# A change to a kernel

A Trainium2 kernel in raw Bass. Each change is traced through the code before it is run; then its result is given, and at the end why.

## The inputs

From the reference program:

~~~python
D_MODEL = 1024
BATCH = 1
SEQ = 256
DEPTH = 2
N_MIXERS = 2
N_SELF_HEADS = 12
N_MEM_HEADS = 4
HEAD_DIM = 64
SELF_WIDTH = N_SELF_HEADS * HEAD_DIM
MEM_WIDTH = N_MEM_HEADS * HEAD_DIM
MIX_WIDTH = SELF_WIDTH + MEM_WIDTH
N_MEM = 256
D_FF = -(-8 * D_MODEL // (3 * 256)) * 256
FOX_Q_BLOCK = 128
MOBA_BLOCK = 256
MOBA_TOPK = 3
MOBA_Q_CHUNK = 32
N_FOX_LAYERS = (DEPTH + 1) // 2
N_MOBA_LAYERS = DEPTH // 2
FOX_PROJ = 3 * SELF_WIDTH + N_SELF_HEADS + MEM_WIDTH
MOBA_PROJ = 3 * SELF_WIDTH + MEM_WIDTH
NEG = -1e30
RMS_EPS = 1e-6
DEPTH_2 = 1
MLA_HEADS = 16
MLA_Q_RANK = 256
MLA_KV_RANK = 256
MLA_NOPE_DIM = 64
MLA_ROPE_DIM = 32
MLA_QK_DIM = MLA_NOPE_DIM + MLA_ROPE_DIM
MLA_V_DIM = D_MODEL // MLA_HEADS
ROPE_THETA = 10000.0
DIFF_HEADS = 8
DIFF_QK_DIM = 64
DIFF_V_DIM = D_MODEL // DIFF_HEADS
N_EXPERTS = 16
CAPACITY_FACTOR = 2
EXPERT_FF = 2 * D_MODEL
Q_BLOCK = 128
EPS = 1e-6
IN_WIDTH = sum(IN_COLS)
_drawn_inputs = setup_inputs
def setup_inputs(seed=0):
    out = dict(first_inputs(seed))
    for name, value in second_inputs(seed + 1).items():
        if name != "x":
            out[name + "_2"] = value
    return out
def setup_inputs(seed=0):
    import zlib
    import numpy as np
    out = dict(_drawn_inputs(seed))
    spreads = {}
    factors = {'norm_mem': 8.0,
     'attn_norm_w_2': 3.377,
     'b_gate_2': 8.0,
     'mla_q_norm_w_2': 8.0,
     'mla_kv_norm_w_2': 8.0,
     'mla_q_hnorm_w_2': 8.0,
     'mla_k_hnorm_w_2': 8.0,
     'diff_q_hnorm_w_2': 6.173,
     'diff_k_hnorm_w_2': 5.092,
     'diff_subln_w_2': 5.149,
     'ffn_norm_w_2': 4.511}
    for name, (base, spread) in spreads.items():
        noise = np.random.default_rng([zlib.crc32(name.encode()), seed]).standard_normal(out[name].shape)
        drawn = base * np.exp(spread * noise) if base else spread * noise
        out[name] = __import__('jax').numpy.asarray(drawn.astype(out[name].dtype))
    for name, factor in factors.items():
        out[name] = (out[name] * factor).astype(out[name].dtype)
    return out
~~~

## The kernel

This version passes the check below. Parts that the changes do not touch are left out, as marked.

~~~python
import math
from contextlib import ExitStack
import numpy as np
import concourse.bass as bass
from concourse import mybir
F32 = mybir.dt.float32
F32R = mybir.dt.float32r
BF16 = mybir.dt.bfloat16
I32 = mybir.dt.int32
ALU = mybir.AluOpType
ACT = mybir.ActivationFunctionType
X = mybir.AxisListType.X
P = 128
S = 256
NT = S // P
D = 1024
KD = D // P
# ... lines 18 to 23 left out
MLA_H, MLA_QK, MLA_NOPE, MLA_ROPE = 16, 96, 64, 32
# ... lines 25 to 27 left out
NE = 16
CAP = 2 * S // NE
# ... lines 30 to 35 left out
UNIT = 256
FFN_STEPS = FF // UNIT
EU = 12
ESLOTS = 10
EW = 4096
ROW = {"mix0": 0, "mix1": 8, "mem0": 16, "mem1": 24, "ffn0": 32, "ffn1": 40, "attn": 48,
       "ffn2": 56, "bgate": 64, "mlaq": 80, "mlakv": 82, "subln": 84}
NROWS = 85
def build(nc, x, mem, norm_mix, norm_mem, norm_ffn, norm_final, w_in_fox, b_fgate, w_in_moba,
# ... lines 45 to 48 left out
    with ctx:
        def sb(name, shape, dt=F32):
            return ctx.enter_context(nc.sbuf_tensor(name, shape, dt))
        def sem(name):
            return ctx.enter_context(nc.semaphore(name))
        bank = [ctx.enter_context(nc.psum_tensor(f"bank{i}", [P, 512], F32)) for i in range(8)]
        def b2(i):
            return bank[i][:, :].rearrange("p (a n) -> p a n", a=2)
        def shared(name, shape, dt1, name2, shape2, dt2, of=None):
            with nc.sbuf_tensor(name, shape, dt1) as one:
                pass
            return one, (of or ctx).enter_context(nc.sbuf_tensor(name2, shape2, dt2))
        ARENA = 16384
        with ExitStack() as front:
            def fsb(name, shape, dt=F32):
                return front.enter_context(nc.sbuf_tensor(name, shape, dt))
# ... lines 65 to 68 left out
            s_sb = fsb("s_sb", [P, 4, S])
            p_sb = fsb("p_sb", [P, 4, S])
            pT_sb = fsb("pT_sb", [P, 2, 2, S])
            sel, bias_sb = shared("sel", [P, NT, NE, CAP], F32R, "bias_sb", [P, 4, S], F32, front)
        ew = sb("ew", [P, ESLOTS, EW])
        h = sb("h", [P, NT, D])
        tok_r, tok = shared("tok_r", [P, NT, D], F32R, "tok", [P, NT, D], F32)
# ... lines 76 to 78 left out
        xeT = sb("xeT", [P, KD, NE * CAP])
        hidH, gate_lo = shared("hidH", [P, 4, S], F32R, "gate_lo", [P, 4, S], F32)
        hidL, gate_hi = shared("hidL", [P, 4, S], F32R, "gate_hi", [P, 4, S], F32)
        zeros = sb("zeros", [P, 512], BF16)
        cols = sb("cols", [P, NROWS])
        ident = sb("ident", [P, P])
        tri = sb("tri", [P, P])
        ss = sb("ss", [P, 64])
        rms = sb("rms", [P, 64])
        rstd = sb("rstd", [P, 64])
        nmax = sb("nmax", [P, 32])
        rsum = sb("rsum", [P, 32])
        rinv = sb("rinv", [P, 32])
        eps_col = sb("eps_col", [P, 1])
        table_in = sb("table_in", [P, 16], BF16)
        bf = sb("bf", [NSELF, 1])
        ones_e = sb("ones_e", [NE, S])
        Ft = sb("Ft", [P, NT, NSELF])
        pos_i = sb("pos_i", [P, NT], I32)
        pos_f = sb("pos_f", [P, NT])
        ifreq = sb("ifreq", [P, HALF])
        ang = sb("ang", [P, 3, NT, HALF])
        cs = sb("cs", [P, 2, NT, HALF])
# ... lines 102 to 108 stand in the diff
        keyt = sb("keyt", [P, NT, NE])
        ecols = sb("ecols", [P, KD])
        def view(off, *dims, split=False):
            n = int(np.prod(dims))
            assert off + n <= ARENA, (off, n)
            a = (arena_r if split else arena)[:, off:off + n]
# ... lines 115 to 142 left out
        kr = view(7168, NT, MLA_ROPE)
# ... lines 144 to 162 left out
            return (gate_lo, gate_hi)[b // 2][:, 2 * (b % 2):2 * (b % 2) + 2, :]
        sg = tok[:, 0, 0:512]
        hid = tok[:, 0, 512:1024]
        hT = tok[:, 1, 0:512].rearrange("p (m n) -> p m n", m=4)
        y_sb = tok[:, 1, 512:768]
        pg = gate_lo[:, 0:2, :].rearrange("p t (q c) -> p t q c", c=CAP)[:, :, 0:4, :]
# ... lines 169 to 174 stand in the diff
            return pT_sb[:, t, 0, 0:P]
        full = [sem(f"full{i}") for i in range(RING)]
        e_full = [sem(f"e_full{i}") for i in range(ESLOTS)]
        w_hi = sem("w_hi")
        w_split = sem("w_split")
        w_used = sem("w_used")
        e_used = sem("e_used")
# ... lines 182 to 196 left out
        gb_u = units(4)
        diff_u = units(12)
        wout2_u = units(4)
        NU = number[0]
        def slot(n):
            return n % RING
# ... lines 203 to 212 stand in the diff
        small_in = sem("small_in")
        wfin_in = sem("wfin_in")
        N_SMALL = 15
        cols_t, cols_ok = sem("cols_t"), sem("cols_ok")
        NORMS = ["mem", "mix0", "ffn0", "mix1", "ffn1", "attn", "ffn2"]
        nrm = {k: sem(f"norm_{k}") for k in ("sq", "sum", "rms", "rstd", "diag", "tr", "act", "dve")}
        fin = {k: sem(f"fin_{k}") for k in ("sq", "sum", "rms", "rstd", "out")}
        ADDS = {"sq": 2 * NT, "sum": 1, "rms": 1, "rstd": 1, "diag": NT, "tr": 4, "act": KD, "dve": KD}
        tok_hi, tok_lo = sem("tok_hi"), sem("tok_lo")
        rows0 = sem("rows0")
        def norm_at(name, k, v):
            before = NORMS.index(name) - (k == "dve")
# ... lines 225 to 232 stand in the diff
        att_adds = {k: 32 for k in ("min", "exp")}
        att_adds.update({k: 16 for k in ("score", "tr", "pT", "pv")})
        att_adds.update(bias=48, rinv=4, o=4, oT=4, oTa=4, oTd=4)
        att_base = {n: {k: i * v for k, v in att_adds.items()} for i, n in enumerate(ATTS)}
        att_base["dif"]["bias"] = 2 * att_adds["bias"]
        ang_step = sem("ang_step")
        dif_w, dif_mix = sem("dif_w"), sem("dif_mix")
        wo_add = [sem(f"wo_add{L}") for L in range(3)]
        sg_ok = [sem(f"sg_ok{L}") for L in range(2)]
        hid_f = [sem(f"hid_f{L}") for L in range(2)]
        hidH_ok = [sem(f"hidH_ok{L}") for L in range(2)]
        hid_ok = [sem(f"hid_ok{L}") for L in range(2)]
        ffn_out = [sem(f"ffn_out{L}") for L in range(2)]
        c_ev, c_sq, c_rms, c_rstd, c_hat, c_tr, cT_ok, kr_mm, kr_ok = (sem(n) for n in (
            "c_ev", "c_sq", "c_rms", "c_rstd", "c_hat", "c_tr", "cT_ok", "kr_mm", "kr_ok"))
        cTh, gb_ok, sub_ok = sem("cTh"), sem("gb_ok"), sem("sub_ok")
        quad_ev, kkr, hn_sq, hn_ss, hn_rms, hn_rinv, hn_mul = (sem(n) for n in (
            "quad_ev", "kkr", "hn_sq", "hn_ss", "hn_rms", "hn_rinv", "hn_mul"))
        rope_ok, qk_tr, qk_ev = sem("rope_ok"), sem("qk_tr"), sem("qk_ev")
        tab_v, tab_s, hcol_ok, lam_s, lam_ok = (sem(n) for n in (
            "tab_v", "tab_s", "hcol_ok", "lam_s", "lam_ok"))
        mTH, mTL, posr_in, posr_ok = sem("mTH"), sem("mTL"), sem("posr_in"), sem("posr_ok")
        gate_ev, mg_ok, dproj_ev = sem("gate_ev"), sem("mg_ok"), sem("dproj_ev")
        dn_sq, dn_ss, dn_rms, dn_rinv, dn_mul, dqk_tr, dqk_ev = (sem(n) for n in (
            "dn_sq", "dn_ss", "dn_rms", "dn_rinv", "dn_mul", "dqk_tr", "dqk_ev"))
        sn_sq, sn_ss, sn_rms, sn_rinv, sn_mul, absd_ok = (sem(n) for n in (
# ... lines 259 to 264 stand in the diff
        def piece(t_, i):
            return t_[:, i // 2, 512 * (i % 2):512 * (i % 2) + 512]
        def out_bank(i):
            return bank[4 + i][:, :]
        def kslice(t, head):
            return t[64 * (head % 2):64 * (head % 2) + 64, head // 2, :]
# ... lines 271 to 316 left out
        def _(sp):
            def load(n, dst, src, i=None):
                if n >= RING:
                    sp.wait_ge(w_split, n - RING + 1 if i is None else i * RING + (n - RING + 1))
                sp.dma_start(dst, src).then_inc(full[slot(n)], 16)
# ... lines 322 to 327 left out
            sp.dma_start(tok[:, :, :], mem[0].rearrange("(t p) d -> p t d", p=P)).then_inc(mem_in, 16)
            load_cols(mem_u[0], MEMPROJ[0][0], MEMPROJ[0][1])
            def vec(r, src, n):
                sp.dma_start(vrows[r:r + n, :], src).then_inc(vec_in, 16)
# ... lines 332 to 341 left out
            sp.dma_start(h[:, :, :], x[0].rearrange("(t p) d -> p t d", p=P)).then_inc(x_in, 16)
            for n, (w, c0, _, _) in zip(mem_u[2:], MEMPROJ[2:]):
                load_cols(n, w, c0)
            def small(dst, src, columns=False):
                sp.dma_start(dst, src, allow_slow_non_contiguous=columns).then_inc(small_in, 16)
# ... lines 347 to 361 left out
            for L in range(2):
                for n, (w, c0, _, _) in zip(proj_u[L], projections(L)):
                    load_cols(n, w, c0)
                if L == 0:
                    sp.wait_ge(w_used, mem_u[-1] + 1)
# ... lines 367 to 401 left out
            def load_expert(e, u):
                g = e * EU + u
                if u < 8:
                    src = (e_gate, e_up)[u // 4][0, e].rearrange("(u p m) f -> u p (m f)", p=P, m=2)[u % 4]
                else:
                    src = e_down[0, e].rearrange("(u p m) d -> u p (m d)", p=P, m=4)[u - 8]
                sp.dma_start(ew[:, eslot(g), :], src).then_inc(e_full[eslot(g)], 16)
            dif = att_base["dif"]
            sp.wait_ge(att["pv"], dif["pv"] + 16)
            for g in range(3):
                load_expert(0, g)
            sp.wait_ge(w_split, NU - 4)
            load_expert(0, 3)
            sp.wait_ge(sn_ss, 4)
            sp.wait_ge(mTL, 4)
            load_expert(0, 4)
            sp.wait_ge(w_split, NU)
            load_expert(0, 5)
            load_expert(0, 6)
# ... lines 421 to 430 stand in the diff
                sp.wait_ge(e_add, 4 * (NE - 1) + q + 1)
                sp.dma_start(out[0].rearrange("(t p) d -> p t d", p=P)[:, :, cols_], h[:, :, cols_])\
                    .then_inc(out_done, 16)
            sp.wait_ge(out_done, 16 * 4)
        @block.gpsimd
        def _(pool):
            pool.memset(ident[:, :], 0.0).then_inc(consts, 1)
# ... lines 438 to 441 left out
            pool.affine_select(out=ident[:, :], in_=ident[:, :], compare_op=ALU.not_equal, fill=1.0,
                               base=0, pattern=[[-1, P]], channel_multiplier=1).then_inc(consts, 1)
            pool.affine_select(out=tri[:, :], in_=tri[:, :], compare_op=ALU.is_ge, fill=BIG,
                               base=0, pattern=[[-1, P]], channel_multiplier=1).then_inc(consts, 1)
            pool.memset(ones_e[:, :], 1.0).then_inc(more_consts, 1)
            pool.iota(distm[:, 0:P], pattern=[[-1, P]], base=0, channel_multiplier=1,
                      allow_small_or_imprecise_dtypes=True).then_inc(more_consts, 1)
            pool.iota(distm[:, P:P + S], pattern=[[-1, S]], base=P, channel_multiplier=1,
                      allow_small_or_imprecise_dtypes=True).then_inc(more_consts, 1)
            pool.wait_ge(more_consts, 3)
            pool.affine_select(out=distm[:, 0:P], in_=distm[:, 0:P], compare_op=ALU.is_ge,
                               fill=1e33, base=0, pattern=[[-1, P]], channel_multiplier=1)\
                .then_inc(more_consts, 1)
# ... lines 455 to 461 stand in the diff
                pool.memset(ifreq[:, i:i + 1], float(f)).then_inc(more_consts, 1)
            for L in range(2):
                base = att_base[f"a{L}"]
                if L == 0:
                    pool.wait_ge(f_ev, 7)
# ... lines 467 to 469 left out
                for n, m in enumerate(BIASED):
# ... lines 471 to 475 left out
                    if L == 1:
                        pool.tensor_scalar(o, distm[:, P * qt:P * qt + w], slopes[hd], None, ALU.mult)\
                            .then_inc(att["bias"], 2)
                        continue
                    pool.tensor_scalar(o, Fbc[:, hd, 0:w], Ft[:, qt, hd:hd + 1], None, ALU.subtract)\
                        .then_inc(att["bias"], 1)
                    pool.wait_ge(att["bias"], base["bias"] + 2 * n + 1)
                    diag = bias_sb[:, n % 4, w - P:w]
                    pool.tensor_tensor(diag, diag, tri[:, :], ALU.add).then_inc(att["bias"], 1)
            pool.wait_ge(tab_s, 2)
            n = 0
            for i, t_ in enumerate((q_tok, k_tok)):
                for t in range(NT):
# ... lines 489 to 491 left out
                    x1, x2 = xr[:, :, 0:HALF], xr[:, :, HALF:MLA_ROPE]
                    wb = wrope[:, i:i + 1, :].broadcast_to([P, MLA_H, MLA_ROPE])
                    sn = cs[:, 0, t:t + 1, :].broadcast_to([P, MLA_H, HALF])
                    co = cs[:, 1, t:t + 1, :].broadcast_to([P, MLA_H, HALF])
                    pool.tensor_tensor(xr, xr, wb, ALU.mult).then_inc(rope_ok, 1)
                    pool.wait_ge(rope_ok, 7 * step + 1)
                    for j, (a_, b_) in enumerate(((x1, co), (x2, sn), (x1, sn), (x2, co))):
                        pool.tensor_tensor(rt[:, j], a_, b_, ALU.mult).then_inc(rope_ok, 1)
                    pool.wait_ge(rope_ok, 7 * step + 5)
                    pool.tensor_tensor(x1, rt[:, 0], rt[:, 1], ALU.subtract).then_inc(rope_ok, 1)
                    pool.tensor_tensor(x2, rt[:, 2], rt[:, 3], ALU.add).then_inc(rope_ok, 1)
# ... lines 503 to 505 left out
            for t_ in (gate_lo, gate_hi):
                pool.tensor_scalar(t_[:, :, :], t_[:, :, :], lamv[:, 6:7], None, ALU.mult).then_inc(gb_ok, 1)
            pool.wait_ge(mg_ok, 4)
            pool.dma_start(posr_i, positions[0:1, :].broadcast_to([P, S])).then_inc(posr_in, 16)
# ... lines 510 to 512 left out
            for n in range(16):
# ... lines 514 to 516 left out
                pool.tensor_scalar(bias_sb[:, n % 4, :], absd[:, qt, :], dslopes[hd], None, ALU.mult)\
                    .then_inc(att["bias"], 1)
        @block.scalar
        def _(act):
            def row(r):
                return cols[:, r:r + 1]
            def high(n, i=None):
# ... lines 524 to 531 left out
                act.activation(wH[:, n % 2, w], ring[:, slot(n), w], ACT.Copy).then_inc(w_hi, 1)
            def product(n, i=None):
                if n + 2 < NU:
                    high(n + 2, i)
                act.wait_ge(w_used, n + 1 if i is None else i * RING + (n + 1))
# ... lines 537 to 540 left out
            def squares(name, src, ready, step):
# ... lines 542 to 551 left out
                act.activation(rms[:, 0:NT], ss[:, 4:4 + NT], ACT.Sqrt, bias=eps_col[:, 0:1],
                               scale=1.0 / D).then_inc(n["rms"], 1)
            def evac_norm(name, wrow, first=4):
                for k in range(KD):
                    b = k // 2
                    if k % 2 == 0:
                        act.wait_ge(nrm["tr"], norm_at(name, "tr", b + 1))
                    act.activation(xH[:, k, :], b2(first + b)[:, k % 2, :], ACT.Copy, scale=row(wrow + k))\
                        .then_inc(nrm["act"], 1)
            def turned(n):
# ... lines 562 to 565 left out
                act.activation(pT_sb[:, n % 2, 0, :], bank[4 + n % 2][:, 0:S], ACT.Copy).then_inc(att["pT"], 1)
# ... lines 567 to 614 left out
            for L in range(2):
# ... lines 616 to 620 left out
                if L == 0:
# ... lines 622 to 627 left out
                    act.wait_ge(f_act, 2)
                    act.activation(fz[:, 1, :], fz[:, 1, :], ACT.Exp, scale=-1.0).then_inc(f_act, 1)
                    act.wait_ge(f_act, 3)
                    act.activation(fz[:, 2, :], fz[:, 1, :], ACT.Ln, bias=1.0).then_inc(f_act, 1)
                for u, (n, (_, _, _, dst)) in enumerate(zip(proj_u[L], projections(L))):
# ... lines 633 to 635 left out
                    act.activation(dst, b2(u % 4), ACT.Copy, scale=PROJ_SCALE[u]).then_inc(proj_ev[L], 1)
# ... lines 637 to 640 left out
                    if L == 1 and u == 5:
                        act.wait_ge(lam_s, 2)
                        act.activation(lamv[:, 2:4], lamv[:, 0:2], ACT.Exp).then_inc(lam_s, 1)
# ... lines 644 to 675 left out
            for u, n in enumerate(c_u):
                product(n)
                act.activation(c_tok[:, :, RANK * u:RANK * u + RANK], b2(u), ACT.Copy).then_inc(c_ev, 1)
# ... lines 679 to 685 left out
            for c in range(4):
                act.wait_ge(c_tr, c // 2 + 1)
                r = ROW["mlaq"] + c if c < 2 else ROW["mlakv"] + c - 2
                act.activation(hidH[:, c, :], b2(c // 2)[:, c % 2, :], ACT.Copy, scale=row(r)).then_inc(cTh, 1)
            def gates(us, dst):
                for u, n in enumerate(us):
                    product(n)
                    for j in range(2):
                        c = 2 * u + j + (0 if us is ga_u else KD)
                        act.activation(dst(u)[:, j, :], b2(u)[:, j, :], ACT.Sigmoid,
                                       bias=row(ROW["bgate"] + c)).then_inc(gate_ev, 1)
            def head_squares(which, t_, scratch, s_, width_):
# ... lines 698 to 703 left out
                act.activation(rms[:, 32 * which:32 * which + 32], ss[:, 32 * which:32 * which + 32], ACT.Sqrt,
                               bias=eps_col[:, 0:1], scale=1.0 / width_).then_inc(rms_, 1)
            def turned_heads(which):
                for b in range(8):
                    act.wait_ge(qk_tr, 8 * which + b + 1)
                    act.activation((qTm, kTm)[which][0:MLA_QK, 2 * b:2 * b + 2, :], b2((b + 4) % 8)[0:MLA_QK],
                                   ACT.Copy, scale=hcol[0:MLA_QK, which:which + 1]).then_inc(qk_ev, 1)
            hn = (hn_sq, hn_ss, hn_rms)
            for n, u in enumerate(uq_u):
                product(u)
                for i in range(4):
                    t, half = i // 2, i % 2
                    src = bank[4 * n + i][:, 0:384].rearrange("p (h d) -> p h d", d=MLA_QK)
                    hd = 8 * n + 4 * half
                    act.activation(q_tok[:, t, hd:hd + 4, :], src, ACT.Copy).then_inc(quad_ev, 2)
# ... lines 719 to 723 left out
            for n, u in enumerate(ukv_u):
                product(u)
                for i in range(4):
                    t, half = i // 2, i % 2
                    src = bank[4 * n + i][:, :].rearrange("p (h d) -> p h d", d=P)
                    hd = 8 * n + 4 * half
                    act.activation(k_tok[:, t, hd:hd + 4, 0:MLA_NOPE], src[:, :, 0:MLA_NOPE], ACT.Copy)\
                        .then_inc(quad_ev, 1)
                    vd = v_mla[:, t, HD * hd:HD * hd + 4 * HD].rearrange("p (h d) -> p h d", d=HD)
                    act.activation(vd, src[:, :, MLA_NOPE:P], ACT.Copy).then_inc(quad_ev, 1)
            act.wait_ge(quad_ev, 32)
            act.wait_ge(kkr, 2)
            head_squares(1, k_tok, sq, hn, MLA_QK)
            gates(gb_u, gbT)
# ... lines 738 to 743 stand in the diff
                if u < 8:
                    t_, c0 = (dq_tok, dk_tok)[u // 4], 4 * (u % 4)
                    act.activation(t_[:, :, c0:c0 + 4, :], b2(u % 4).rearrange("p t (h d) -> p t h d", d=HD),
                                   ACT.Copy).then_inc(dproj_ev, 1)
                    if u % 4 == 3:
                        act.wait_ge(dproj_ev, u + 1)
                        head_squares(u // 4, t_, sqd, dn, HD)
                else:
                    c0 = UNIT * (u - 8)
                    act.activation(v_d[:, :, c0:c0 + UNIT], b2(u % 4), ACT.Copy).then_inc(dproj_ev, 1)
                if u in (8, 11):
                    which = u // 11
                    if which:
                        preload(ACT.Exp)
                    for b in range(4):
                        act.wait_ge(dqk_tr, 4 * which + b + 1)
                        act.activation((dqT, dkT)[which][:, 2 * b:2 * b + 2, :], b2(4 + b), ACT.Copy,
                                       scale=hcol[:, 2 + which:3 + which]).then_inc(dqk_ev, 1)
# ... lines 762 to 766 left out
            act.activation(rms[:, 0:16], ss[:, 0:16], ACT.Sqrt, bias=eps_col[:, 0:1], scale=1.0 / P)\
                .then_inc(sn_rms, 1)
            for b in range(4):
                act.wait_ge(mg_ok, 4 + 2 * b + 2)
                act.activation(xH[:, 2 * b:2 * b + 2, :], mT[:, 2 * b:2 * b + 2, :], ACT.Copy).then_inc(mTH, 1)
            for n in wout2_u[0:2]:
                high(n + 2)
            squares("ffn2", h, wo_add[2], 1)
            preload(ACT.Exp)
            act.wait_ge(nrm["rstd"], norm_at("ffn2", "rstd", 1))
            for t in range(NT):
                act.activation(tokH[t], h[:, t, :], ACT.Copy, scale=rstd[:, t:t + 1]).then_inc(tok_hi, 1)
# ... lines 779 to 795 stand in the diff
                act.activation(y_sb, bank[3][:, 0:256], ACT.Copy).then_inc(e_y, 1)
        @block.tensor
        def _(pe):
            def passes(out, l, r, start, stop):
                (lh, ll), (rh, rl) = l, r
                pe.matmul(out, lh, rh, start=start, stop=False)
                pe.matmul(out, lh, rl, start=False, stop=False)
                return pe.matmul(out, ll, rh, start=False, stop=stop)
# ... lines 804 to 806 left out
            def x_part(k, cols=slice(0, S)):
                return xH[:, k, cols], xL[:, k, cols]
            def transposes(name, src, first=4):
# ... lines 810 to 813 left out
                for b in range(4):
                    for j in range(2):
                        for t in range(NT):
                            k = 2 * b + j
                            mm = pe.matmul(b2(first + b)[:, j, P * t:P * t + P], src[:, t, P * k:P * k + P],
# ... lines 819 to 823 left out
            def chunk_ready(k):
                if fresh:
                    pe.wait_ge(fresh[0][0], fresh[0][1] + k + 1)
                    if k == KD - 1:
                        fresh.clear()
            def unit_mm(n, outs, how, i=None, part=x_part):
                pe.wait_ge(w_split, n + 1 if i is None else i * RING + (n + 1))
# ... lines 831 to 909 left out
            def thin(out, w, k, t=None, start=True, stop=True):
                cols_ = slice(0, S) if t is None else slice(P * t, P * t + P)
                chunk_ready(k)
                for j, part in enumerate(x_part(k, cols_)):
                    x_ = part.bitcast(F32)
                    l, r = (w, x_) if t is None else (x_, w)
                    mm = pe.matmul(out, l, r, start=(start and j == 0), stop=(stop and j == 1))
                return mm
# ... lines 918 to 921 left out
            for j, n in enumerate(mem_u):
# ... lines 923 to 927 left out
                unit_mm(n, halves(n % 4), MEMPROJ[j][2],
                        part=lambda k, cols=slice(0, S): (memH[L][:, k, cols], memL[L][:, k, cols]))
# ... lines 930 to 1008 left out
            mm.then_inc(kr_mm, 1)
# ... lines 1010 to 1018 left out
            def up_projection(us, w, c0):
                for n, u in enumerate(us):
                    pe.wait_ge(w_split, u + 1)
                    wv = [t[:, u % 2, 0:4 * w].rearrange("p (k n) -> p k n", k=2) for t in (wH, wL)]
                    for i in range(4):
                        t, half = i // 2, i % 2
# ... lines 1025 to 1074 left out
            for i in range(16 + 3):
# ... lines 1076 to 1096 left out
                if 0 <= i - 2 < 16:
# ... lines 1098 to 1102 left out
                    for kt in range(2):
                        mm = pe.transpose(bank[4 + n % 2][:, P * kt:P * kt + P],
                                          mix_sb[:, n % 2, P * kt:P * kt + P], ident[:, :])
                    mm.then_inc(att["tr"], 1)
            keep_busy(16, 4)
            turn_outputs("dif", 4, sn_mul)
# ... lines 1109 to 1151 stand in the diff
                            for j in range(4):
                                mm = pe.matmul(bank[half][32 * j:32 * j + 32, :],
                                               xeT[:, k, CAP * e:CAP * e + CAP],
# ... lines 1155 to 1160 stand in the diff
                    mm = pe.transpose(bank[2][:, P * m:P * m + P], hid[:, m:512:4], ident[:, :])
                mm.then_inc(e_hTm, 1)
                pe.wait_ge(e_hT, e + 1)
                for j in range(4):
                    w_ = arrived(8 + j).rearrange("p (m d) -> p m d", m=4)
                    for m in range(4):
# ... lines 1167 to 1170 left out
                    mm.then_inc(e_used, 1)
                pe.wait_ge(e_y, e + 1)
                for q in range(4):
                    for t in range(NT):
                        mm = pe.matmul(b2(4 + q)[:, t, :], pgT[32 * q:32 * q + 32, t, :],
# ... lines 1176 to 1178 left out
        def _(dve):
            def low(n, i=None):
                w = slice(0, 1536 if n in uq_u else SLOT)
                dve.wait_ge(w_hi, n + 1 if i is None else i * RING + (n + 1))
                dve.tensor_tensor(wL[:, n % 2, w], ring[:, slot(n), w], wH[:, n % 2, w].bitcast(F32),
                                  ALU.subtract).then_inc(w_split, 1)
            def roots(name):
# ... lines 1186 to 1190 left out
                for t in range(NT):
                    dve.tensor_scalar(diag(t), ident[:, :], rstd[:, t:t + 1], None, ALU.mult)\
# ... lines 1193 to 1196 left out
            def evac_norm(name, wrow, first=4):
                for k in range(KD):
                    dve.wait_ge(nrm["act"], norm_at(name, "act", k // 2 * 2 + 2))
                    dve.scalar_tensor_tensor(out=xL[:, k, :], in0=b2(first + k // 2)[:, k % 2, :],
                                             scalar=cols[:, wrow + k:wrow + k + 1], in1=xH[:, k, :].bitcast(F32),
                                             op0=ALU.mult, op1=ALU.subtract).then_inc(nrm["dve"], 1)
            def map_min(base, m, w, biased, slot, nbias):
                dve.wait_ge(att["score"], base["score"] + m // 2 + 1)
                if biased:
                    dve.wait_ge(att["bias"], base["bias"] + nbias)
                    if m >= 4:
                        dve.wait_ge(att["exp"], base["exp"] + m - 3)
                    dve.tensor_tensor_reduce(s_sb[:, m % 4, 0:w], bank[m % 4][:, 0:w], bias_sb[:, slot, 0:w],
                                             1.0, HUGE, ALU.add, ALU.min, nmax[:, m:m + 1]).then_inc(att["min"], 1)
                else:
                    dve.tensor_reduce(nmax[:, m:m + 1], bank[m % 4][:, 0:w], X, ALU.min).then_inc(att["min"], 1)
            def attention(name, kind):
                base = att_base[name]
                for i in range(NMAP // 2 + 2):
# ... lines 1216 to 1220 left out
                    if 0 <= i - 1 < NMAP // 2:
# ... lines 1222 to 1226 left out
                        dve.tensor_copy(pT_sb[:, c % 2, :, 0:w], b2(4 + c % 2)[:, :, 0:w]).then_inc(att["pT"], 1)
                    if i >= 2 and (i - 2) % 4 == 3:
# ... lines 1229 to 1234 left out
                        dve.tensor_tensor(tok[:, qt, 512 * hg:512 * hg + 512].rearrange("p (j d) -> p j d", d=HD),
                                          bank[6 + g % 2][:, :].rearrange("p (j d) -> p j d", d=HD),
                                          rinv[:, 8 * g:8 * g + 8].rearrange("p (j a) -> p j a", a=1)
                                          .broadcast_to([P, 8, HD]), ALU.mult).then_inc(att["o"], 1)
            def evac_oT(name):
                for b in range(4):
                    dve.wait_ge(att["oTa"], att_base[name]["oTa"] + b + 1)
                    dve.tensor_tensor(xL[:, 2 * b:2 * b + 2, :], b2(b), xH[:, 2 * b:2 * b + 2, :].bitcast(F32),
                                      ALU.subtract).then_inc(att["oTd"], 1)
            def angles():
# ... lines 1245 to 1253 left out
                for t in range(NT):
                    dve.tensor_scalar(ang[:, 0, t, :], ifreq[:, :], pos_f[:, t:t + 1], None, ALU.mult).then_inc(tab_v, 1)
# ... lines 1256 to 1317 left out
            for L in range(2):
# ... lines 1319 to 1353 left out
                def gated(n, par, c, i=None):
                    dve.wait_ge(sg_ok[L], c)
                    dve.wait_ge(w_used, n + 1 if i is None else i * RING + (n + 1))
# ... lines 1357 to 1381 left out
            for i in range(2 * NT):
                dve.scalar_tensor_tensor(out=piece(h, i), in0=piece(h, i), scalar=rstd[:, i // 2:i // 2 + 1],
                                         in1=wfin[:, 512 * (i % 2):512 * (i % 2) + 512],
                                         op0=ALU.mult, op1=ALU.mult).then_inc(fin["out"], 1)
# ... lines 1386 to 1393 left out
            for i in range(4):
                v_ = c_tok[:, i % 2, RANK * (i // 2):RANK * (i // 2) + RANK]
                dve.tensor_scalar(v_, v_, rstd[:, i:i + 1], None, ALU.mult).then_inc(c_hat, 1)
# ... lines 1397 to 1402 left out
            dve.wait_ge(kr_mm, 1)
            dve.tensor_copy(kr[:, :, :].rearrange("p t d -> p (t d)"), bank[2][:, 0:NT * MLA_ROPE]).then_inc(kr_ok, 1)
            def head_sums(which, scratch, s_):
                sq_, ss_, rms_, rinv_ = s_
                at = 32 * which
                for t in range(NT):
                    dve.wait_ge(sq_, 2 * which + t + 1)
                    dve.tensor_reduce(ss[:, at + 16 * t:at + 16 * t + 16], scratch[t], X, ALU.add).then_inc(ss_, 1)
# ... lines 1411 to 1413 left out
            def head_scale(which, t_, t, done, width_):
                at = 32 * which + 16 * t
                dve.tensor_tensor(t_[:, t], t_[:, t], rstd[:, at:at + 16].rearrange("p (h a) -> p h a", a=1)
                                  .broadcast_to([P, 16, width_]), ALU.mult).then_inc(done, 1)
# ... lines 1418 to 1428 left out
            for t in range(NT):
                dve.tensor_copy(k_tok[:, t, :, MLA_NOPE:MLA_QK],
                                kr[:, t:t + 1, :].broadcast_to([P, MLA_H, MLA_ROPE])).then_inc(kkr, 1)
# ... lines 1432 to 1441 left out
            for b in range(4):
                dve.wait_ge(att["oT"], att_base["mla"]["oT"] + b + 1)
                dve.tensor_tensor(mT[:, 2 * b:2 * b + 2, :], b2(b), gaT[:, 2 * b:2 * b + 2, :], ALU.mult)\
# ... lines 1445 to 1448 left out
            for t in range(NT):
                dve.tensor_scalar(absd[:, t, :], posr_f, pos_f[:, t:t + 1], None, ALU.subtract)\
                    .then_inc(absd_ok, 1)
            dve.wait_ge(absd_ok, 2)
            for t in range(NT):
                dve.scalar_tensor_tensor(out=absd[:, t, :], in0=absd[:, t, :], scalar=-1.0, in1=absd[:, t, :],
                                         op0=ALU.mult, op1=ALU.max).then_inc(absd_ok, 1)
            dn = (dn_sq, dn_ss, dn_rms, dn_rinv)
            for u, n in enumerate(diff_u):
                low(n + 2)
                if u in (3, 7):
                    which = u // 4
# ... lines 1461 to 1466 stand in the diff
                dve.wait_ge(sn_sq, g + 1)
                dve.tensor_reduce(ss[:, 4 * g:4 * g + 4], sub_sq(g).rearrange("p (h d) -> p h d", d=P), X, ALU.add)\
                    .then_inc(sn_ss, 1)
            for i in range(16 + 3):
                if i in (10, 14):
                    sub_sum((i - 10) // 4)
# ... lines 1473 to 1475 left out
                if 0 <= i - 1 < 16:
                    n = i - 1
                    pr = slice(2 * n, 2 * n + 2)
# ... lines 1479 to 1482 left out
                    dve.tensor_scalar(p_sb[:, sl + 1, :], p_sb[:, sl + 1, :], rinv[:, 2 * n + 1:2 * n + 2],
                                      lamv[:, 5:6], ALU.mult, ALU.mult).then_inc(dif_w, 1)
# ... lines 1485 to 1487 left out
                    dve.scalar_tensor_tensor(out=mix_sb[:, n % 2, :], in0=p_sb[:, sl, :],
                                             scalar=rinv[:, 2 * n:2 * n + 1], in1=p_sb[:, sl + 1, :],
                                             op0=ALU.mult, op1=ALU.add).then_inc(dif_mix, 1)
# ... lines 1491 to 1500 left out
            for g in range(4):
                hg, qt = g // 2, g % 2
                tv = tok[:, qt, 512 * hg:512 * hg + 512].rearrange("p (h d) -> p h d", d=P)
                dve.tensor_tensor(tv, tv, rstd[:, 4 * g:4 * g + 4].rearrange("p (h a) -> p h a", a=1)
                                  .broadcast_to([P, 4, P]), ALU.mult).then_inc(sn_mul, 1)
            dve.wait_ge(gb_ok, 2)
            for b in range(4):
                m_ = mT[:, 2 * b:2 * b + 2, :]
                dve.wait_ge(att["oT"], base["oT"] + b + 1)
                dve.tensor_tensor(gbT(b), b2(b), gbT(b), ALU.mult).then_inc(mg_ok, 1)
                dve.wait_ge(mg_ok, 4 + 2 * b + 1)
                dve.tensor_tensor(m_, m_, gbT(b), ALU.add).then_inc(mg_ok, 1)
                dve.wait_ge(mTH, b + 1)
                dve.tensor_tensor(xL[:, 2 * b:2 * b + 2, :], m_, xH[:, 2 * b:2 * b + 2, :].bitcast(F32),
                                  ALU.subtract).then_inc(mTL, 1)
            for n in wout2_u[0:2]:
# ... lines 1517 to 1537 stand in the diff
            for r in range(CAP // 8):
                dve.max(top8[:, r, :], work).then_inc(ro_key, 1)
                dve.wait_ge(ro_key, 2 * r + 2)
                dve.match_replace(work, top8[:, r, :], work, -1.0).then_inc(ro_key, 1)
                dve.wait_ge(ro_key, 2 * r + 3)
            dve.tensor_scalar(affT[:, 1, :], work, -1.0, None, ALU.is_equal).then_inc(ro_key, 1)
            dve.wait_ge(ro_key, 10)
# ... lines 1545 to 1565 stand in the diff
                                      .broadcast_to([P, 4, CAP]), keyt[:, t, e:e + 1], aff[:, t, e:e + 1],
                                      ALU.is_equal, ALU.mult).then_inc(pg_ok, 1)
                dve.wait_ge(e_sg, e + 1)
                dve.wait_ge(e_used, e * EU + 8)
                dve.tensor_tensor(hid, sg, bank[1][:, :], ALU.mult).then_inc(e_hid, 1)
                for q in range(4):
                    dve.wait_ge(e_cmb, e * 4 + (q + 1))
                    hv = h[:, :, 256 * q:256 * q + 256]
                    dve.tensor_tensor(hv, hv, b2(4 + q), ALU.add).then_inc(e_add, 1)
# ... lines 1575 to 1594 left out
~~~

## The check

Each version is built for the chip and then run in the instruction-level simulator with its race detector on. The run must end, and the outputs must be finite and agree with the reference within bounds. A version can fail by a data race, a semaphore race, a deadlock, NaN or inf, wrong values, a read of memory that it has not written, or a refusal by the build. The simulator fills memory that was never written with NaN and refuses most reads of bytes that still belong to an earlier tile.

## Change 1, to the kernel above

~~~diff
--- before.py
+++ after.py
@@ -102,7 +102,7 @@
         wrope = sb("wrope", [P, 2, MLA_ROPE])
         hcol = sb("hcol", [P, 4])
         lamv = sb("lamv", [P, 8])
-        wkr = sb("wkr", [P, KD, MLA_ROPE])
+        wkr_r, wkr = shared("wkr_r", [P, KD, MLA_ROPE], F32R, "wkr", [P, KD, MLA_ROPE], F32)
         wr = sb("wr", [P, KD, NE])
         aff = sb("aff", [P, NT, NE])
         slots_c = sb("slots_c", [P, CAP])
@@ -169,6 +169,8 @@
         pgT = gate_hi[:, 0, :].rearrange("p (t n) -> p t n", t=NT)
         top8 = s_sb[0:NE, 0, 0:CAP].rearrange("p (r c) -> p r c", c=8)
         affT = p_sb[0:NE, 0:3, :]
+        logitsT = s_sb[0:NE, 1, :]
+        wrH, wrL = (wkr_r[:, :, NE * i:NE * i + NE] for i in range(2))
         tokH = [tok_r[:, t, :] for t in range(NT)]
         tokL = [t_[:, :, :].rearrange("p a b -> p (a b)") for t_ in (hidH, hidL)]
         def diag(t):
@@ -203,10 +205,11 @@
         def landed_at(n):
             return 16 * (n // RING + 1)
         EORDER = (0, 1, 2, 5, 3, 4, 6, 7, 8, 9)
+        FIRST = ESLOTS - 1
         def eslot(g):
-            return EORDER[g % ESLOTS]
+            return EORDER[g if g < FIRST else (g - FIRST) % ESLOTS]
         def e_landed(g):
-            return 16 * (g // ESLOTS + 1)
+            return 16 if g < FIRST else 16 * ((g - FIRST) // ESLOTS + 1 + ((g - FIRST) % ESLOTS < FIRST))
         consts = sem("consts")
         more_consts = sem("more_consts")
         x_in, mem_in, vec_in = sem("x_in"), sem("mem_in"), sem("vec_in")
@@ -225,8 +228,8 @@
             return before * ADDS[k] + v
         mem_ok, mem_sp, mem_ev = sem("mem_ok"), sem("mem_sp"), sem("mem_ev")
         proj_ev = [sem(f"proj_ev{L}") for L in range(2)]
-        f_mm, f_act, f_dve, f_t, f_bc, f_ev = (sem(n) for n in
-                                               ("f_mm", "f_act", "f_dve", "f_t", "f_bc", "f_ev"))
+        f_mm, f_act, f_dve, f_bc, f_ev = (sem(n) for n in
+                                               ("f_mm", "f_act", "f_dve", "f_bc", "f_ev"))
         ATTS = ["a0", "a1", "mla", "dif"]
         att = {k: sem(f"att_{k}") for k in ("bias", "score", "min", "exp", "tr", "pT", "pv",
                                             "rinv", "o", "oT", "oTa", "oTd")}
@@ -259,6 +262,7 @@
             "sn_sq", "sn_ss", "sn_rms", "sn_rinv", "sn_mul", "absd_ok"))
         ro_mm, ro_v, ro_e, ro_tr, ro_key, ro_kt, sel_ok, xe_mm, xe_ev, xe_evd = (sem(n) for n in (
             "ro_mm", "ro_v", "ro_e", "ro_tr", "ro_key", "ro_kt", "sel_ok", "xe_mm", "xe_ev", "xe_evd"))
+        wr_parts, ro_lt = sem("wr_parts"), sem("ro_lt")
         pg_ok, pg_tr, pgT_ok, e_sg, e_hid, e_hTm, e_hT, e_y, e_cmb, e_add, out_done = (
             sem(n) for n in ("pg_ok", "pg_tr", "pgT_ok", "e_sg", "e_hid", "e_hTm", "e_hT",
                              "e_y", "e_cmb", "e_add", "out_done"))
@@ -421,10 +425,11 @@
             sp.wait_ge(w_used, NU)
             load_expert(0, 7)
             load_expert(0, 8)
-            sp.wait_ge(xe_mm, KD)
-            load_expert(0, 9)
-            for g in range(ESLOTS, NE * EU):
-                sp.wait_ge(e_used, g - ESLOTS + 1)
+            for g in range(FIRST, NE * EU):
+                if g == 2 * FIRST:
+                    sp.wait_ge(xe_mm, 2 * KD)
+                else:
+                    sp.wait_ge(e_used, g - FIRST + 1 if g < 2 * FIRST else g - ESLOTS + 1)
                 load_expert(g // EU, g % EU)
             for q in range(4):
                 cols_ = slice(256 * q, 256 * q + 256)
@@ -455,7 +460,7 @@
             pool.affine_select(out=distm[:, P:P + S], in_=distm[:, P:P + S], compare_op=ALU.is_ge,
                                fill=1e33, base=P, pattern=[[-1, S]], channel_multiplier=1)\
                 .then_inc(more_consts, 1)
-            pool.iota(slots_c[:, :], pattern=[[1, CAP]], base=0, channel_multiplier=0,
+            pool.iota(slots_c[:, :], pattern=[[1, CAP]], base=1, channel_multiplier=0,
                       allow_small_or_imprecise_dtypes=True).then_inc(more_consts, 1)
             for i in range(HALF):
                 f = np.float32(1.0) / np.power(np.float32(10000.0), np.float32(2 * i / MLA_ROPE))
@@ -738,6 +743,8 @@
             preload(ACT.Exp)
             turned_heads(1)
             exps("mla", "mla")
+            act.wait_ge(kr_mm, 1)
+            act.activation(wrH, wr[:, :, :], ACT.Copy).then_inc(wr_parts, 1)
             dn = (dn_sq, dn_ss, dn_rms)
             for u, n in enumerate(diff_u):
                 product(n)
@@ -779,17 +786,18 @@
             evac_norm("ffn2", ROW["ffn2"])
             act.wait_ge(ro_v, 1)
             for t in range(NT):
-                act.activation(aff[:, t, :], bank[0][:, NE * t:NE * t + NE], ACT.Exp, bias=nmax[:, t:t + 1],
+                act.activation(aff[:, t, :], bank[1][:, NE * t:NE * t + NE], ACT.Exp, bias=nmax[:, t:t + 1],
                                accum_out=rsum[:, t:t + 1]).then_inc(ro_e, 1)
-            for k in range(0, KD, 2):
-                act.wait_ge(xe_mm, k + 1)
-                act.activation(xeT[:, k, :], bank[k][:, :], ACT.Copy, scale=ecols[:, k:k + 1])\
-                    .then_inc(xe_ev, 1)
+            for part in range(2):
+                for k in range(0, KD, 2):
+                    act.wait_ge(xe_mm, KD * part + k + 2)
+                    act.activation(xeT[:, k, S * part:S * part + S], b2(4 * part + k // 2)[:, 0, :], ACT.Copy,
+                                   scale=ecols[:, k:k + 1]).then_inc(xe_ev, 1)
             for e in range(NE):
+                act.wait_ge(e_used, e * EU + 4)
+                act.activation(sg, bank[0][:, :], ACT.Silu).then_inc(e_sg, 1)
                 act.wait_ge(pg_tr, e + 1)
                 act.activation(pgT.rearrange("p t n -> p (t n)"), bank[2][:, 0:S], ACT.Copy).then_inc(pgT_ok, 1)
-                act.wait_ge(e_used, e * EU + 4)
-                act.activation(sg, bank[0][:, :], ACT.Silu).then_inc(e_sg, 1)
                 act.wait_ge(e_hTm, e + 1)
                 act.activation(hT.rearrange("p a b -> p (a b)"), bank[2][:, :], ACT.Copy).then_inc(e_hT, 1)
                 act.wait_ge(e_used, e * EU + EU)
@@ -1109,43 +1117,47 @@
             out_proj(wout2_u, mTL, 0, 1)
             transposes("ffn2", h)
             normed("ffn2")
+            pe.wait_ge(wr_parts, 2)
+            for k in range(KD):
+                chunk_ready(k)
+                mm = passes(bank[0][0:NE, 0:S], (wrH[:, k, :], wrL[:, k, :]), x_part(k), k == 0, k == KD - 1)
+            mm.then_inc(ro_mm, 1)
+            pe.wait_ge(ro_lt, 1)
             for t in range(NT):
-                for k in range(KD):
-                    mm = thin(bank[0][:, NE * t:NE * t + NE], wr[:, k, :], k, t, k == 0, k == KD - 1)
-            mm.then_inc(ro_mm, 1)
+                mm = pe.transpose(bank[1][:, NE * t:NE * t + NE], logitsT[:, P * t:P * t + P], ident[0:NE, 0:NE])
+            mm.then_inc(ro_tr, 1)
             pe.wait_ge(ro_v, 4)
             for t in range(NT):
                 mm = pe.transpose(bank[5][0:NE, P * t:P * t + P], aff[:, t, :], ident[:, :])
             mm.then_inc(ro_tr, 1)
             keep_busy(18, 7)
-            pe.wait_ge(ro_key, 14)
+            pe.wait_ge(ro_key, 12)
             for t in range(NT):
                 mm = pe.transpose(bank[6][:, NE * t:NE * t + NE], affT[:, 0, P * t:P * t + P], ident[0:NE, 0:NE])
             mm.then_inc(ro_tr, 1)
-            pe.wait_ge(sel_ok, 2)
+            def gather(part_):
+                pe.wait_ge(sel_ok, 2 * part_ + 2)
+                e0 = NE // 2 * part_
+                for k in range(KD):
+                    for t in range(NT):
+                        for part in (tokH, tokL):
+                            c0 = 2 * P * (k // 2) + k % 2
+                            mm = pe.matmul(b2(4 * part_ + k // 2)[:, k % 2, :], part[t][:, c0:c0 + 2 * P - 1:2],
+                                           sel[:, t, e0:e0 + NE // 2, :].rearrange("p e c -> p (e c)"),
+                                           start=(t == 0 and part is tokH), stop=(t == 1 and part is tokL))
+                    mm.then_inc(xe_mm, 1)
             pe.wait_ge(tok_lo, 2)
-            for k in range(KD):
-                for t in range(NT):
-                    for part in (tokH, tokL):
-                        c0 = 2 * P * (k // 2) + k % 2
-                        mm = pe.matmul(bank[k][:, :], part[t][:, c0:c0 + 2 * P - 1:2],
-                                       sel[:, t].rearrange("p e c -> p (e c)"),
-                                       start=(t == 0 and part is tokH), stop=(t == 1 and part is tokL))
-                mm.then_inc(xe_mm, 1)
-            pe.wait_ge(xe_ev, 4)
-            pe.wait_ge(xe_evd, 4)
+            gather(0)
             for e in range(NE):
                 def arrived(u):
                     g = e * EU + u
                     pe.wait_ge(e_full[eslot(g)], e_landed(g))
                     return ew[:, eslot(g), :]
-                pe.wait_ge(pg_ok, e * 2 + 2)
-                for t in range(NT):
-                    mm = pe.transpose(bank[2][:, P * t:P * t + P], pg[:, t].rearrange("p q c -> p (q c)"),
-                                      ident[:, :])
-                mm.then_inc(pg_tr, 1)
                 for half in range(2):
                     for u in range(4):
+                        if e in (0, NE // 2) and half == 0:
+                            pe.wait_ge(xe_ev, 8 * e // NE + u + 1)
+                            pe.wait_ge(xe_evd, 8 * e // NE + u + 1)
                         w_ = arrived(4 * half + u).rearrange("p (m f) -> p m f", m=2)
                         for m in range(2):
                             k = 2 * u + m
@@ -1155,6 +1167,13 @@
                                                w_[:, m, 512 * j:512 * j + 512],
                                                start=(k == 0), stop=(k == KD - 1))
                         mm.then_inc(e_used, 1)
+                    if e == 0 and half == 0:
+                        gather(1)
+                pe.wait_ge(pg_ok, e * 2 + 2)
+                for t in range(NT):
+                    mm = pe.transpose(bank[2][:, P * t:P * t + P], pg[:, t].rearrange("p q c -> p (q c)"),
+                                      ident[:, :])
+                mm.then_inc(pg_tr, 1)
                 pe.wait_ge(pgT_ok, e + 1)
                 pe.wait_ge(e_hid, e + 1)
                 for m in range(4):
@@ -1461,6 +1480,8 @@
                     head_sums(which, sqd, dn)
                     for t in range(NT):
                         head_scale(which, (dq_tok, dk_tok)[which], t, dn_mul, HD)
+            dve.wait_ge(wr_parts, 1)
+            dve.tensor_tensor(wrL, wr[:, :, :], wrH.bitcast(F32), ALU.subtract).then_inc(wr_parts, 1)
             dve.wait_ge(lam_ok, 2)
             base = att_base["dif"]
             def sub_sum(g):
@@ -1517,21 +1538,25 @@
                 low(n + 2)
             add_out(wout2_u[-1], wo_add[2])
             roots("ffn2")
-            for t in range(NT):
+            evac_norm("ffn2", ROW["ffn2"])
+            def token_low(t):
                 dve.wait_ge(tok_hi, t + 1)
                 dve.scalar_tensor_tensor(out=tokL[t], in0=h[:, t, :], scalar=rstd[:, t:t + 1],
                                          in1=tokH[t].bitcast(F32), op0=ALU.mult, op1=ALU.subtract)\
                     .then_inc(tok_lo, 1)
-            evac_norm("ffn2", ROW["ffn2"])
             dve.wait_ge(ro_mm, 1)
-            dve.tensor_reduce(nmax[:, 0:NT], bank[0][:, 0:NT * NE].rearrange("p (t e) -> p t e", e=NE), X, ALU.max,
+            dve.tensor_copy(logitsT, bank[0][0:NE, 0:S]).then_inc(ro_lt, 1)
+            token_low(0)
+            dve.wait_ge(ro_tr, 1)
+            dve.tensor_reduce(nmax[:, 0:NT], bank[1][:, 0:NT * NE].rearrange("p (t e) -> p t e", e=NE), X, ALU.max,
                               negate=True).then_inc(ro_v, 1)
+            token_low(1)
             dve.wait_ge(ro_e, 2)
             dve.reciprocal(rinv[:, 0:NT], rsum[:, 0:NT]).then_inc(ro_v, 1)
             dve.wait_ge(ro_v, 2)
             for t in range(NT):
                 dve.tensor_scalar(aff[:, t, :], aff[:, t, :], rinv[:, t:t + 1], None, ALU.mult).then_inc(ro_v, 1)
-            dve.wait_ge(ro_tr, 1)
+            dve.wait_ge(ro_tr, 2)
             work = affT[:, 0, :]
             dve.tensor_copy(work, bank[5][0:NE, 0:S]).then_inc(ro_key, 1)
             dve.wait_ge(ro_key, 1)
@@ -1545,21 +1570,24 @@
             dve.tensor_tensor_scan(affT[:, 2, :], ones_e[:, :], affT[:, 1, :], 0.0, ALU.mult, ALU.add)\
                 .then_inc(ro_key, 1)
             dve.wait_ge(ro_key, 11)
-            dve.tensor_tensor(affT[:, 2, :], affT[:, 2, :], affT[:, 1, :], ALU.mult).then_inc(ro_key, 1)
-            dve.wait_ge(ro_key, 12)
-            dve.tensor_scalar(affT[:, 0, :], affT[:, 2, :], -1.0, None, ALU.add).then_inc(ro_key, 2)
-            dve.wait_ge(ro_tr, 2)
+            dve.tensor_tensor(affT[:, 0, :], affT[:, 2, :], affT[:, 1, :], ALU.mult).then_inc(ro_key, 1)
+            dve.wait_ge(ro_tr, 3)
             dve.tensor_copy(keyt[:, :, :].rearrange("p t e -> p (t e)"), bank[6][:, 0:NT * NE]).then_inc(ro_kt, 1)
             dve.wait_ge(ro_kt, 1)
-            for t in range(NT):
-                dve.tensor_tensor(sel[:, t], keyt[:, t, :].rearrange("p (e a) -> p e a", a=1)
-                                  .broadcast_to([P, NE, CAP]),
-                                  slots_c[:, :].rearrange("p (a c) -> p a c", a=1).broadcast_to([P, NE, CAP]),
-                                  ALU.is_equal).then_inc(sel_ok, 1)
-            for k in range(1, KD, 2):
-                dve.wait_ge(xe_mm, k + 1)
-                dve.tensor_scalar(xeT[:, k, :], bank[k][:, :], ecols[:, k:k + 1], None,
-                                  ALU.mult).then_inc(xe_evd, 1)
+            def choose(part):
+                es = slice(NE // 2 * part, NE // 2 * part + NE // 2)
+                for t in range(NT):
+                    dve.tensor_tensor(sel[:, t, es, :], keyt[:, t, es].rearrange("p (e a) -> p e a", a=1)
+                                      .broadcast_to([P, NE // 2, CAP]),
+                                      slots_c[:, :].rearrange("p (a c) -> p a c", a=1)
+                                      .broadcast_to([P, NE // 2, CAP]), ALU.is_equal).then_inc(sel_ok, 1)
+            choose(0)
+            choose(1)
+            for part in range(2):
+                for k in range(1, KD, 2):
+                    dve.wait_ge(xe_mm, KD * part + k + 1)
+                    dve.tensor_scalar(xeT[:, k, S * part:S * part + S], b2(4 * part + k // 2)[:, 1, :],
+                                      ecols[:, k:k + 1], None, ALU.mult).then_inc(xe_evd, 1)
             for e in range(NE):
                 for t in range(NT):
                     dve.tensor_scalar(pg[:, t], slots_c[:, :].rearrange("p (a c) -> p a c", a=1)
~~~

### Trace

1. The hunks in order:
   - `wkr` gains an F32R alias `wkr_r` through `shared`.
   - New names: `logitsT` (`s_sb[0:NE, 1]`), and `wrH`, `wrL` (halves of `wkr_r`).
   - `FIRST`, `eslot` and `e_landed` renumber the expert slots.
   - `f_t` goes; `wr_parts` and `ro_lt` come.
   - The SP expert loop starts at g = 9, with `xe_mm >= 16` at g = 18.
   - `slots_c` starts at 1.
   - ACT writes `wrH`, reads `bank[1]` for the Exp, evacuates `xeT` in two parts, and runs Silu before the `pgT` copy.
   - PE computes transposed logits in bank 0, transposes them into bank 1, gathers in two parts (banks 0-3 and 4-7), and moves the `pg` transposes later.
   - DVE writes `wrL`, copies the logits, moves `token_low`, shortens the key chain, splits `sel`, and evacuates odd chunks from shared banks.

2. `wkr_r` and `wkr` have the same bytes, so there is no growth. Could `wrH` overwrite `wkr` while it is in use? ACT has `act.wait_ge(kr_mm, 1)`, and `mm.then_inc(kr_mm, 1)` follows the matmuls. DVE writes `wrL` after `wr_parts` 1, which itself follows `kr_mm`; PE waits for 2. The load of `wr` is in lines left out. Closed as far as printed.

3. Logits: `passes(bank[0][0:NE, 0:S], (wrH.., wrL..), x_part(k), ..)` has a stationary operand of 128x16 and a moving operand of 128x256, giving 16x256 in one bank. All four parts are F32R. `chunk_ready(k)` runs once for each k and clears at 7. DVE copies to `logitsT` and raises `ro_lt`; PE waits for that before transposing [16,128] with `ident[0:NE, 0:NE]` into `bank[1]`, then raises `ro_tr` to 1. `aff` takes it to 2 and the key to 3, and DVE waits for 1, 2 and 3. ACT reads bank 1 after `ro_v` 1, which follows DVE's reduce. Order holds.

4. Key chain: the copy makes `ro_key` 1, four rounds of two make 9, `is_equal` 10, scan 11, mult 12. PE waits for 12. The mult writes `affT[:, 0]`, last read by `is_equal`, which completed before the wait for 10. An unchosen token has key 0 and a chosen one its rank 1..32; `slots_c` now holds 1..32. The `sel` and `pg` comparisons both use it, so the values agree.

5. Slots:
   - g = 0..8 take `EORDER[0..8]` and wait for 16.
   - g = 9 is slot 0, after `e_used >= 1`, landed 16*(0+1+1) = 32.
   - g = 12 is slot 5, whose last unit was 3, after `e_used >= 4`.
   - g = 17 is slot 8, after 9, landed 32.
   - g = 18 is slot 9, first load, landed 16, after `xe_mm >= 16`.
   - g = 19 is slot 0, last unit 9, after 10, landed 48.
   - g = 28 is slot 9, landed 32, after 19.
   - g = 191 gives (182 % 10) = 2, so slot 2, last unit 181, after 182.

   Each count matches. The front tensors lie beneath `ew`; the exact offsets depend on lines left out, but the first nine loads keep their waits, and slot 9 now waits for both gathers.

6. Can this deadlock? `gather(1)` follows units 0..3, which are loaded without it. Unit 9 needs g = 9, which needs `e_used` 1. The wait at g = 18 needs only `gather(1)`. DVE reaches `pg` after `xe_mm` 16, and PE's `pg_ok` wait comes after `gather(1)`. At e = 0 PE asks `xe_ev` and `xe_evd` for u+1, and at e = 8 for 4+u+1; the totals are 8 each. No cycle.

7. Does Silu overwrite `tokH` while `gather(1)` reads it? `sg` is `tok[:, 0, 0:512]`, the bytes of `tok_r`, and `e_used >= 4` is met before `gather(1)`. But ACT's earlier loop ends with `act.wait_ge(xe_mm, KD * part + k + 2)` = 8+6+2 = 16, so Silu is behind both gathers. `pg` over `hidH` comes after DVE's wait of 8+7+1 = 16. Closed by those waits.

8. PE against the gathered banks: half 0, u = 0 writes bank 0 after `xe_ev` 1 and `xe_evd` 1, the two readers of bank 0. Half 1 writes bank 1 after u = 3's waits for 4. The `pg` transposes write bank 2 after those. Part 1's banks 4-7 were read earlier: the norm's by DVE through `chunk_ready`, bank 5 before `ro_key` 1, bank 6 before `ro_kt`. The first combine into 4-7 follows `e_y` and `e_hid`, both behind part 1's evacuations. Fine.

9. PE against ACT inside a gather: k = 0 fills `b2(0)[:, 0, :]` and k = 1 fills `b2(0)[:, 1, :]`, the same bank. The second `start` clears written-bits only after the first group is complete. ACT waits for k+2 = 2, so PE has left bank 0. Closed.

10. ACT against DVE on that bank? ACT, k = 0, part 0: wait `xe_mm >= 2`, read `b2(0)[:, 0, :]`. DVE, k = 1: `dve.wait_ge(xe_mm, KD * part + k + 1)` = 2, read `b2(0)[:, 1, :]`. Both cover all 128 partitions of bank 0 and are released by the same increment. ACT raises `xe_ev` and DVE `xe_evd`, which only PE awaits. The pairs recur at 4, 6, 8 on banks 1-3, and at 10, 12, 14, 16 on banks 4-7. Nothing puts either engine first.

11. Do two reads matter? The Trainium skill's PSUM page says any two different engines among TensorE, ScalarE and VectorE on one bank and quadrant at once raise a collision, ScalarE read with VectorE read included, even at disjoint columns. The old code had `bank[k]` per k, so even and odd k never shared a bank. `evac_norm` on DVE waits `norm_at(name, "act", k // 2 * 2 + 2)`: for k = 0 it waits for both of ACT's reads of the bank, more than the data needs. The new loops have no such wait.

12. Could timing separate them? DVE must finish `choose(1)` first, which may delay its first read, but it is not a wait by ACT. By the later pairs both engines sit on the same PE increment. The separation is not enforced.

13. Ranking: the counts, aliases and slots hold. The one fault found is the pair of unordered PSUM reads in one bank by ScalarE and VectorE, met first at the `xeT` evacuation of part 0. What remains uncertain is whether the detector treats read against read as a conflict. The forecast is a PSUM bank conflict there.

Verdict before the run: it fails with a data race (chance of passing: 36 in 100).

### Result

The version failed with a data race.

~~~text
PsumBankConflict: PSUM bank conflict (core 0): Activation READ(bank0) and the earlier DVE READ(bank0) both use PSUM bank 0, partitions 0-31, and nothing orders them: the earlier instruction is DVE instruction #751 and engine Activation is only synchronized with DVE instructions through #748.
Prior Instruction I-11381 : DVE TensorScalarPtr wait:S[xe_mm]>=2 out=[dt.float32@xeT_set+512:[[4096, 128], [1, 256]]] in=[dt.float32@bank0_set+256:[[512, 128], [1, 256]], dt.float32@ecols_set+1:[[8, 128], [1, 1]]] op0=AluOpType.mult reverse0=False op1=AluOpType.bypass reverse1=False apply_transpose=False is_tensor_scalar_addr=False is_scalar_tensor_tensor=False is_tensor_tensor_scan=False negate_second_output=False  update:S[xe_evd]++1
Current Instruction I-2143 : ACT Activation wait:S[xe_mm]>=2 out=[dt.float32@xeT_set:[[4096, 128], [1, 256]]] in=[dt.float32@bank0_set:[[512, 128], [1, 256]], 0, dt.float32@ecols_set:[[8, 128], [1, 1]], 0] func=ActivationFunctionType.Copy  update:S[xe_ev]++1
  Fil
~~~

## Trying a fix

Step 10 found it: in bank 0, ACT's I-2143 reads columns 0-255 and DVE's I-11381 (#751) columns 256-511, both on `xe_mm` >= 2; ACT knows DVE only through #748. DVE must follow `xe_ev`, in both parts. The message is cut at "Fil".

~~~diff
--- before.py
+++ after.py
@@ -1587,4 +1587,5 @@
                 for k in range(1, KD, 2):
                     dve.wait_ge(xe_mm, KD * part + k + 1)
+                    dve.wait_ge(xe_ev, KD // 2 * part + k // 2 + 1)
                     dve.tensor_scalar(xeT[:, k, S * part:S * part + S], b2(4 * part + k // 2)[:, 1, :],
                                       ecols[:, k:k + 1], None, ALU.mult).then_inc(xe_evd, 1)
~~~

ACT raises `xe_ev` once per bank, so DVE waits for 1 to 4 in part 0 and 5 to 8 in part 1, each counting ACT's read of that same bank. ACT's loop awaits only PE, and PE's `gather(1)` needs just the first four pairs, so no cycle arises. The remaining risk is a second fault behind the first, in the reordered expert loop or a slot over left-out tensors. Chance of passing: 86 in 100.

The patched version passed the check.

The pass confirms the added order clears the conflict in the simulator, and no second fault showed; the patched version was not run on a chip. The patch cures the fault: DVE's read of each bank follows ACT's, in both parts. It gives up DVE going first in a bank, while work on different banks may still overlap. Making ACT wait on `xe_evd` instead is another place to mend.

## Why change 1 failed

The deciding rule is in the Trainium skill's PSUM page: ScalarE and VectorE reads of one bank and quadrant collide when they run at the same time, even at disjoint columns. Before the change each chunk had its own `bank[k]`, so no order was needed here. On a chip, overlapping reads would raise the error and mostly return wrong data; this kernel was not run there.

The trace in hindsight. Step 10 decided it, and step 11 supplied the rule and the old bank layout. The doubt left in step 13, whether read against read counts as a conflict, is settled by the message: it does. Step 12's possible separation by timing was rightly rejected as unenforced. Step 2's load of `wr` and step 5's arena offsets rested on left-out lines; the pass of the patched version shows no fault there in the simulator. The trace named no second fault.

To carry over. When a change packs two products into one PSUM bank, check whether ScalarE and VectorE evacuate its halves with nothing that orders one after the other: even two reads at disjoint columns need an order when they touch the same quadrant of the bank, unless one engine does both.
